# A change to a kernel

A Trainium2 kernel in Tile. Each change is traced through the code before it is run; then its result is given, and at the end why.

## The inputs

From the reference program:

~~~python
D_MODEL = 1024
BATCH = 1
SEQ = 256
DEPTH = 2
N_MIXERS = 2
HEAD_DIM = 64
A_Q_HEADS = D_MODEL // HEAD_DIM
A_KV_HEADS = A_Q_HEADS // 4
A_GROUP = A_Q_HEADS // A_KV_HEADS
WINDOW = 128
B_HEADS = D_MODEL // HEAD_DIM
BLOCK = 128
REL_BUCKETS = 32
REL_MAX_DIST = 128
D_FF = 2816
EPS = 1e-6
FORGET_BIAS_INIT = 2.0
N_A_LAYERS = (DEPTH + 1) // 2
N_B_LAYERS = DEPTH // 2
A_IN = (A_Q_HEADS + 2 * A_KV_HEADS) * HEAD_DIM
B_IN = 3 * B_HEADS * HEAD_DIM + B_HEADS
kernel_name = 'hybrid_swa_sink_fox_macaron_adaln'
_drawn_inputs = setup_inputs
def setup_inputs(seed: int = 0) -> dict:
    key = jax.random.key(seed)
    ks = jax.random.split(key, 20)
    D = D_MODEL
    def nrm(k, shape, s):
        return jax.random.normal(k, shape, jnp.float32) * s
    return {
        'x': nrm(ks[0], (BATCH, SEQ, D), 1.0),
        'c': nrm(ks[1], (BATCH, D), 1.0),
        'ada_w': nrm(ks[2], (DEPTH, D, 9 * D), 0.5 * D ** -0.5),
        'ada_b': nrm(ks[3], (DEPTH, 9 * D), 0.02),
        'norm_g': 1.0 + nrm(ks[4], (DEPTH, 3, D), 0.02),
        'ffn_w13': nrm(ks[5], (DEPTH, 2, D, 2 * D_FF), D ** -0.5),
        'ffn_w2': nrm(ks[6], (DEPTH, 2, D_FF, D), D_FF ** -0.5),
        'rel_bias': nrm(ks[7], (REL_BUCKETS, A_Q_HEADS), 0.5),
        'swa_w_in': nrm(ks[8], (N_A_LAYERS, D, A_IN), D ** -0.5),
        'swa_w_out': nrm(ks[9], (N_A_LAYERS, A_Q_HEADS * HEAD_DIM, D), (A_Q_HEADS * HEAD_DIM) ** -0.5),
        'swa_q_g': 1.0 + nrm(ks[10], (N_A_LAYERS, HEAD_DIM), 0.02),
        'swa_k_g': 1.0 + nrm(ks[11], (N_A_LAYERS, HEAD_DIM), 0.02),
        'swa_sink': nrm(ks[12], (N_A_LAYERS, A_Q_HEADS), 0.5),
        'fox_w_in': nrm(ks[13], (N_B_LAYERS, D, B_IN), D ** -0.5),
        'fox_w_out': nrm(ks[14], (N_B_LAYERS, B_HEADS * HEAD_DIM, D), (B_HEADS * HEAD_DIM) ** -0.5),
        'fox_b_f': FORGET_BIAS_INIT + nrm(ks[15], (N_B_LAYERS, B_HEADS), 0.1),
        'fox_q_g': 1.0 + nrm(ks[16], (N_B_LAYERS, HEAD_DIM), 0.02),
        'fox_k_g': 1.0 + nrm(ks[17], (N_B_LAYERS, HEAD_DIM), 0.02),
    }
def setup_inputs(seed=0):
    import zlib
    import numpy as np
    out = dict(_drawn_inputs(seed))
    spreads = {}
    factors = {'norm_g': 7.525,
     'swa_q_g': 8.0,
     'swa_k_g': 8.0,
     'swa_sink': 32.004,
     'fox_b_f': 39.192,
     'fox_q_g': 8.0,
     'fox_k_g': 8.0}
    for name, (base, spread) in spreads.items():
        noise = np.random.default_rng([zlib.crc32(name.encode()), seed]).standard_normal(out[name].shape)
        drawn = base * np.exp(spread * noise) if base else spread * noise
        out[name] = __import__('jax').numpy.asarray(drawn.astype(out[name].dtype))
    for name, factor in factors.items():
        out[name] = (out[name] * factor).astype(out[name].dtype)
    return out
~~~

## The kernel

This version passes the check below. Parts that the changes do not touch are left out, as marked.

~~~python
import bisect
import heapq
import math
import numpy as np
import concourse.bass as bass
import concourse.tile as tile
from concourse import bass_isa, mybir
F32 = mybir.dt.float32
F32R = mybir.dt.float32r
AF = mybir.ActivationFunctionType
ALU = mybir.AluOpType
PSUM = bass.MemoryType.PSUM
DRAM = bass.MemoryType.DRAM
P = 128
W = 1024
D = 1024
KT = D // P
S = 256
DFF = 2816
CH = 256
NST = 4
NCH = DFF // CH
HD = 64
NH = 16
BIG = 1.0e30
EPS = 1e-6
TAIL = 4
PACE = [(0.2, 0.95)] + [(0.0, 0.95)] * 5
WINDOW = 40e3
HOLD = 600.0
DMARG = 1368.476
BOTH = 1
AHEAD = (3, 3)
LAG = (3, 2)
NZ = (4, 2, 4, 2)
HOOK = (0, 0)
ALT = 800.0
TC = {}
# ... lines 39 to 64 left out
class Base:
    def __init__(self, pool, shape, dtype, tag, bufs, name):
        self.pool, self.shape, self.dtype, self.tag, self.bufs, self.name = pool, shape, dtype, tag, bufs, name
        self.tile, self.left, self.done, self.key, self.held = None, 0, 0.0, None, False
        self.writer, self.readers = {}, {}
        free = math.prod(shape[1:])
        self.grain = 1 if free <= 64 else 32
    def real(self):
        if self.tile is None:
            kw = {} if self.bufs is None else {"bufs": self.bufs}
            self.tile = self.pool.tile(self.shape, self.dtype, tag=self.tag, name=self.name, **kw)
        return self.tile
class View:
    def __init__(self, base, p, cols, steps):
        self.base, self.p, self.cols, self.steps = base, p, cols, steps
    @property
    def shape(self):
        return (self.p[1] - self.p[0], *self.cols.shape)
    def real(self):
        r = self.base.real()
        for f in self.steps:
            r = f(r)
        return r
    def _with(self, f, p=None, cols=None):
        return View(self.base, p or self.p, self.cols if cols is None else cols, self.steps + [f])
    def __getitem__(self, key):
        k = key if isinstance(key, tuple) else (key,)
        p = self.p
        if k[0] != slice(None):
            p = (self.p[0] + (k[0].start or 0), self.p[0] + k[0].stop)
        return self._with(lambda r: r[key], p, self.cols[k[1:]])
    def rearrange(self, pattern, **sizes):
        return self._with(lambda r: r.rearrange(pattern, **sizes), None, _rearranged(self.cols, pattern, sizes))
    def bitcast(self, dt):
        return self._with(lambda r: r.bitcast(dt))
    def unsqueeze(self, d):
        return self._with(lambda r: r.unsqueeze(d), None, np.expand_dims(self.cols, d - 1))
    def to_broadcast(self, shape):
        return self._with(lambda r: r.to_broadcast(shape), None, np.broadcast_to(self.cols, shape[1:]))
    def custom(self, f):
        return self._with(f)
    def cells(self):
        g = self.base.grain
        cc = {int(c) // g for c in np.unique(self.cols)}
        halves = [h for h in range(2) if self.p[0] < 64 * h + 64 and self.p[1] > 64 * h]
        return [(h, c) for h in halves for c in cc]
class Pool:
    def __init__(self, rec, real, bufs, psum=False):
        self.rec, self.real, self.bufs, self.psum = rec, real, bufs, psum
    def tile(self, shape, dtype, tag=None, name=None, bufs=None):
        b = Base(self.real, shape, dtype, tag or name, bufs, name)
        b.key = (id(self), b.tag)
        b.psum = self.psum
        self.rec.slots[b.key] = bufs or self.bufs
        self.rec.bases.append(b)
        cols = np.arange(math.prod(shape[1:])).reshape(shape[1:])
        return View(b, (0, shape[0]), cols, [])
# ... lines 122 to 125 left out
    def __init__(self, rec, name, real):
        self.rec, self.name, self.real = rec, name, real
    def __getattr__(self, method):
        return lambda *a, **k: self.rec.add(self.name, self.real, method, a, k)
class Recorder:
    def __init__(self):
        self.ops, self.bases, self.slots, self.pe, self.releases = [], [], {}, 0.0, []
        self.bg, self.urgent, self.paced, self.marks = False, None, None, []
    def add(self, eng, real, method, a, k):
# ... lines 135 to 140 left out
        o.start = None
        o.eng, o.deps, o.succ, o.n, o.bg, o.urgent, o.bytes = eng, {}, [], len(self.ops), self.bg, self.urgent, 0
        o.dur = self.cost(eng, method, out, ins, k, o)
        o.alts, o.port = {eng: (o.dur, o.emit)}, self.shares_port(eng, method, out, a, k)
# ... lines 145 to 147 left out
        o.bases = list({id(v.base): v.base for v in outs + ins}.values())
        dep = lambda q: q is not None and q is not o and o.deps.__setitem__(q.n, q)
        for v in ins:
            b = v.base
            for c in v.cells():
                dep(b.writer.get(c))
                b.readers.setdefault(c, {})[eng] = o
            if b.psum and eng != "PE":
                dep(b.writer.get("pe"))
                b.readers.setdefault("pe", {})[eng] = o
        for v in outs:
            b = v.base
            for c in v.cells():
                dep(b.writer.get(c))
                for q in b.readers.pop(c, {}).values():
                    dep(q)
                b.writer[c] = o
            if b.psum and eng == "PE":
                dep(b.writer.get("pe"))
                for q in b.readers.pop("pe", {}).values():
                    dep(q)
                b.writer["pe"] = o
# ... lines 170 to 176 left out
    def call(real, method, a, k):
        un = lambda v: v.real() if isinstance(v, View) else v
        return lambda: getattr(real, method)(*[un(v) for v in a], **{n: un(v) for n, v in k.items()})
    def also(self, o, engine, method, *a, **k):
        ins = [v for v in (*a[0 if "out" in k else 1:], *(v for n, v in k.items() if n not in ("out", "accum_out")))
               if isinstance(v, View)]
        dur = self.cost(engine.name, method, k.get("out", a[0] if a else None), ins, k, o)
        o.alts[engine.name] = dur, self.call(engine.real, method, a, k)
    @staticmethod
    def shares_port(eng, method, out, a, k):
        if eng == "POOL":
            return method not in ("memset", "dma_start")
        if eng != "DVE":
            return False
        n = sum(isinstance(v, View) and not v.base.psum for v in (k.get("in0"), k.get("in1")))
        return n == 2 or method in ("tensor_scalar", "tensor_copy") and not any(
            isinstance(v, View) and v.base.psum for v in (out, *a, k.get("in0")))
    @staticmethod
    def cost(eng, method, out, ins, k, o):
        n = out.cols.size if isinstance(out, View) else 1
        psum = any(v.base.psum for v in ins)
        if method == "dma_start":
            d = out if isinstance(out, View) else ins[0]
# ... lines 200 to 209 left out
        if eng == "ACT":
            return 0.8333 * n + (51 if psum else 94) + 93 * scalars
        if eng == "POOL":
            if k.get("op") == ALU.pow:
# ... lines 214 to 219 left out
        if method in ("tensor_tensor_reduce", "scalar_tensor_tensor"):
            scalars -= "accum_out" in k
        fast = method in ("tensor_scalar", "tensor_copy") and not psum
        return (0.52 if fast else 1.0417) * n + 68 + 60 * scalars
    def run(self, window=None):
        LAT = {("PE", "PE"): 0, ("ACT", "ACT"): 60, ("DVE", "DVE"): 127, ("POOL", "DVE"): 60, ("POOL", "ACT"): 75,
               ("POOL", "POOL"): 20, ("ACT", "PE"): 262, ("DVE", "PE"): 230, ("DVE", "ACT"): 128,
               ("ACT", "DVE"): 131, ("DVE", "POOL"): 155, ("ACT", "POOL"): 159}
        lat = lambda q, o: 975 if q.bytes else LAT.get((q.eng, o.eng), 198 if "PE" in (q.eng, o.eng) else 140)
        window = window or WINDOW
        ops = self.ops
        end = self.pe
# ... lines 232 to 260 left out
        def fits(o):
            need = {}
            for b in o.bases:
                if not b.held:
                    need[b.key] = need.get(b.key, 0) + 1
                    ahead = 0
                    for z in order[b.key]:
                        if z is b or ahead >= free[b.key]:
                            break
                        ahead += not z.held
# ... lines 271 to 282 left out
        for o in ops:
            o.wait, o.ready = len(o.deps), 0.0
            if not o.wait:
                heapq.heappush(pending, (0.0, o.n))
        def finish(o, t, end):
# ... lines 288 to 299 left out
            for s in o.succ:
                s.wait -= 1
                s.ready = max(s.ready, o.end + lat(o, s))
                if not s.wait:
                    heapq.heappush(pending, (s.ready, s.n))
                    heapq.heappush(events, s.ready)
        while len(done) < len(ops):
            if not events:
                raise RuntimeError("no instruction can be issued")
            t = heapq.heappop(events)
            while events and events[0] <= t:
                heapq.heappop(events)
            while pending and pending[0][0] <= t:
                o = ops[heapq.heappop(pending)[1]]
                for e in o.alts:
                    bisect.insort(avail[e], (o.due, o.n))
            while self.releases and self.releases[0][0] <= t:
                free[heapq.heappop(self.releases)[1]] += 1
            for e in engines:
                while busy[e] <= t:
                    pick = None
                    off = max(0.0, t - pes[low].at)
                    soon = [ops[n] for r, n in pending if r < t + 2600 and ops[n].eng == e] if HOLD and e != "PE" else ()
                    for i, (due, n) in enumerate(avail[e][:60]):
                        o = ops[n]
                        if e == "PE" and o.at > pes[low].at + window:
                            break
                        if o.bytes and e == "SP" and len(flight) >= 8 and flight[-8] > t:
                            break
                        if o.port and port["DVE" if e == "POOL" else "POOL"] > t:
                            continue
                        if fits(o):
                            if e != o.eng:
                                dur = o.alts[e][0]
                                back = busy[o.eng] - t
                                for d2, n2 in avail[o.eng]:
                                    if n2 == n or back > 1e4:
                                        break
                                    back += ops[n2].dur
                                if t + dur > t + max(back, 0) + o.dur + ALT:
                                    continue
                            if any(p.ready < t + o.dur and p.due < o.due and p.due + off + HOLD < t + o.dur
                                   for p in soon):
                                break
                            pick = i
                            break
                    if pick is None:
                        break
                    o = ops[avail[e].pop(pick)[1]]
                    if len(o.alts) > 1:
                        for z in o.alts:
                            if z != e:
# ... lines 352 to 354 left out
                    busy[e] = t + o.dur
                    if o.port and e in port:
                        port[e] = busy[e]
                    if e == "PE":
                        while t >= tick + 3413.3:
                            cold = active < 1400
                            active = 0.0
# ... lines 362 to 373 left out
                    heapq.heappush(events, busy[e])
                    while low < len(pes) - 1 and pes[low].start is not None:
                        low += 1
                    finish(o, t, o.end)
# ... lines 378 to 381 left out
def build(tc, nc, ap, out):
    from contextlib import ExitStack
    with ExitStack() as ctx:
        rec = Recorder()
        _build(ctx, rec, tc, nc, ap, out)
        with tc.manual_schedule():
            rec.run()
def _build(ctx, rec, tc, nc, ap, out):
    def pool(name, bufs, **kw):
        return Pool(rec, ctx.enter_context(tc.tile_pool(name=name, bufs=bufs, **kw)), bufs, kw.get("space") == PSUM)
    cp = pool("cp", 1)
    wp = pool("wp", 39)
    bp = pool("bp", 10)
    sp = pool("sp", 8)
    tp = pool("tp", 4)
    mp = pool("mp", 1)
    ps = pool("ps", 8, space=PSUM)
    dr = pool("dr", 1, space=DRAM)
    V, A, G = Engine(rec, "DVE", nc.vector), Engine(rec, "ACT", nc.scalar), Engine(rec, "POOL", nc.gpsimd)
    T, Q = Engine(rec, "PE", nc.tensor), Engine(rec, "SP", nc.sync)
    def psum():
        return ps.tile([P, 512], F32, tag="ps", name="ps")
    def pacc():
        return ps.tile([P, 512], F32, tag="ps", name="pa")
    gate = mp.tile([P, D], F32, name="gate")
# ... lines 407 to 410 left out
    x = [cp.tile([P, D], F32, name=f"x{h}") for h in range(2)]
# ... lines 412 to 414 left out
    colb = cp.tile([P, 2, 9, KT], F32, name="colb")
    A.dma_start(colb, ap["colb"])
    colb1 = cp.tile([P, 2, 3, KT], F32, name="colb1")
    gcol = cp.tile([P, 6, KT], F32, name="gcol")
    A.dma_start(gcol, ap["gcol"])
    ident = cp.tile([P, P], F32, name="ident")
# ... lines 421 to 423 left out
    mhalf = cp.tile([P, 8], F32, name="mhalf")
    G.memset(mhalf, -0.5)
    ones = cp.tile([P, P], F32, name="ones")
    G.memset(ones, 1.0)
    rec.urgent = -60e3
    A.activation(crow, crow, AF.Silu)
    cb = cp.tile([P, D], F32, name="cb")
    for i in range(2):
        pc = psum()
        T.matmul(pc, ones[0:1, :], crow[:, i * 512 : i * 512 + 512], start=True, stop=True)
        A.copy(cb[:, i * 512 : i * 512 + 512], pc)
    rec.urgent = None
    V.tensor_scalar(out=colb1, in0=colb.rearrange("p l (s m) k -> p l s m k", m=3).custom(lambda r: r[:, :, :, 1, :]),
                    scalar1=1.0, scalar2=None, op0=ALU.add)
    qkg = cp.tile([P, 2, 2], F32, name="qkg")
    sink = cp.tile([P, NH], F32, name="sink")
    msink = cp.tile([P, NH], F32, name="msink")
    bfb = cp.tile([P, NH], F32, name="bfb")
    def small_inputs():
        G.dma_start(qkg, ap["qkg"])
        V.tensor_scalar(out=qkg[:, :, 0], in0=qkg[:, :, 0], scalar1=HD ** -0.5, scalar2=None, op0=ALU.mult)
        G.dma_start(sink, ap["sink"].to_broadcast([P, NH]))
        V.tensor_scalar(out=msink, in0=sink, scalar1=-1.0, scalar2=None, op0=ALU.mult)
        G.dma_start(bfb, ap["bf"].to_broadcast([P, NH]))
    def load(src):
        t = wp.tile([P, W], F32, tag="w", name="wraw")
        t = t[:, : src.shape[-1]]
        Q.dma_start(t, src)
        return t
    def split(raw):
        n = raw.shape[-1]
        hi = wp.tile([P, W], F32R, tag="w", name="whi")[:, :n]
        lo = wp.tile([P, W], F32R, tag="w", name="wlo")[:, :n]
        A.copy(hi, raw)
        V.tensor_tensor(out=lo, in0=raw, in1=hi.bitcast(F32), op=ALU.subtract)
        return hi, lo
    plan = []
    def piece(name, *idx):
        a = ap[name]
        for t in idx:
            a = a[t]
        plan.extend((name, a[t]) for t in range(a.shape[0]))
    def plan_ffn(l, f):
        for c in range(NCH):
            if l + f > 0:
                piece("w13b", 2 * l + f - 1, c)
            elif c >= NST:
                piece("w13a", c - NST)
            piece("w2", l, f, c)
# ... lines 473 to 484 left out
    def weights(name, n):
        pieces = plan[used[0] : used[0] + n]
        used[0] += n
        assert all(p[0] in name for p in pieces)
        return [split(load(p[1])) for p in pieces]
    def mm3(o, st, mv, start, stop):
        sh, sl = st
        mh, ml = mv
        T.matmul(o, sh, mh, start=start, stop=False)
        T.matmul(o, sh, ml, start=False, stop=False)
        T.matmul(o, sl, mh, start=False, stop=stop)
    def dot(raw, acc):
        V.scalar_tensor_tensor(out=raw, in0=raw, scalar=1.0, in1=cb, op0=ALU.mult, op1=ALU.mult, accum_out=acc)
    def new_mod():
        return [tp.tile([P, KT], F32, tag=f"mod{i}", name=f"mod{i}", bufs=2) for i in range(3)]
    def mod_finish(l, m, t, k=slice(0, KT)):
        if m % 3 != 1:
            V.tensor_tensor(out=t[:, k], in0=t[:, k], in1=colb[:, l, m, k], op=ALU.add)
        elif k.stop - k.start == 1:
            V.scalar_tensor_tensor(out=t[:, k], in0=t[:, k], scalar=colb1[:, l, m // 3, k],
                                   in1=gcol[:, 3 * l + m // 3, k], op0=ALU.add, op1=ALU.mult)
        else:
            V.tensor_tensor(out=t[:, k], in0=t[:, k], in1=colb1[:, l, m // 3, k], op=ALU.add)
            V.tensor_tensor(out=t[:, k], in0=t[:, k], in1=gcol[:, 3 * l + m // 3, k], op=ALU.mult)
    def ada(l, m, t):
        for k in range(KT):
            dot(load(ap["ada"][l, m, k]), t[:, k : k + 1])
            yield
        mod_finish(l, m, t)
        if m % 3 == 2:
            sc = dr.tile([KT, P], F32, name=f"gsc{l}{m}")
            pt = psum()
            T.transpose(pt[:KT, 0:P], t, ident)
            g = tp.tile([KT, P], F32, tag="grow", name="grow", bufs=1)
            A.copy(g, pt[:KT, 0:P])
            Q.dma_start(sc, g)
            row = sc.custom(lambda r: bass.AP(tensor=r.tensor, offset=r.offset, ap=[[0, P], [1, D]]))
            Q.dma_start(gate, row)
    def new_hT():
        return [[wp.tile([P, 4, S], F32R, tag="w", name=f"hT{i}{j}") for j in range(2)] for i in range(2)]
    def hTk(hT, k, tok):
        return hT[0][k // 4][:, k % 4, tok], hT[1][k // 4][:, k % 4, tok]
    def residual(h, accs, gs, dhs, n):
        for dh in dhs:
            for a in range(0, 512, n):
                c = slice(dh * 512 + a, dh * 512 + a + n)
                t = bp.tile([P, 512], F32, tag="b", name="t")[:, :n]
                V.scalar_tensor_tensor(out=t, in0=gate[:, c], scalar=gs, in1=accs[dh][:, a : a + n],
                                       op0=ALU.mult, op1=ALU.mult)
                V.tensor_tensor(out=x[h][:, c], in0=x[h][:, c], in1=t, op=ALU.add)
                yield c
    def rstd(h):
        ss = tp.tile([P, 2], F32, tag="ss", name="ss")
        for dh in range(2):
            c = slice(dh * 512, dh * 512 + 512)
            t = bp.tile([P, 512], F32, tag="b", name="t")
            A.activation(t, x[h][:, c], AF.Square, scale=1.0 / 32.0, accum_out=ss[:, dh : dh + 1])
        u = tp.tile([P, 1], F32, tag="u", name="u")
        V.tensor_scalar(out=u, in0=ss[:, 0:1], scalar1=ss[:, 1:2], scalar2=EPS, op0=ALU.add, op1=ALU.add)
        rs = tp.tile([P, 1], F32, tag="rs", name="rs")
        G.tensor_tensor(out=rs, in0=u, in1=mhalf[:, 0:1], op=ALU.pow)
        return rs
    def norm(h, eng=None):
        rs = rstd(h)
        xn = []
        for dh in range(2):
            c = slice(dh * 512, dh * 512 + 512)
            t = bp.tile([P, 512], F32, tag="b", name="xn")
            if eng is A:
                A.activation(t, x[h][:, c], AF.Copy, scale=rs)
            else:
                V.tensor_scalar(out=t, in0=x[h][:, c], scalar1=rs, scalar2=None, op0=ALU.mult)
            xn.append(t)
        return xn
    def norm_T(h, xn, mod, hT):
        for dh in range(2):
            pt = psum()
            t = bp.tile([P, 512], F32, tag="b", name="hnat")
            for j in range(4):
                T.transpose(pt[:, j * P : j * P + P], xn[dh][:, j * P : j * P + P], ident)
            for j in range(4):
                k = 4 * dh + j
                jj = slice(j * P, j * P + P)
                if dh:
                    V.tensor_scalar(out=t[:, jj], in0=pt[:, jj], scalar1=mod[1][:, k : k + 1],
                                    scalar2=mod[0][:, k : k + 1], op0=ALU.mult, op1=ALU.add)
                else:
                    A.activation(t[:, jj], pt[:, jj], AF.Identity, scale=mod[1][:, k : k + 1],
                                 bias=mod[0][:, k : k + 1])
            tv = t.rearrange("p (a b) -> p a b", a=4)
            hi = hT[0][dh][:, :, h * P : h * P + P]
            lo = hT[1][dh][:, :, h * P : h * P + P]
            A.copy(hi, tv)
            V.tensor_tensor(out=lo, in0=tv, in1=hi.bitcast(F32), op=ALU.subtract)
    def start(hT):
        xn = [norm(0), norm(1, A)]
        xT = []
        for g in range(2):
            t = wp.tile([P, 4, S], F32, tag="w", name="xT")
            for h in range(2):
                pt = psum()
                for j in range(4):
                    T.transpose(pt[:, j * P : j * P + P], xn[h][g][:, j * P : j * P + P], ident)
                A.copy(t[:, :, h * P : h * P + P], pt.rearrange("p (a b) -> p a b", a=4))
            xT.append(t)
        banks = [[pool_() for _ in range(2)] for pool_ in (pacc, pacc, psum, psum)]
        mod = new_mod()
        def modulated(k):
            for m in range(2):
                dot(load(ap["ada"][0, m, k]), mod[m][:, k : k + 1])
                mod_finish(0, m, mod[m], slice(k, k + 1))
            t = sp.tile([P, S], F32, tag="s", name="h0")
            o = V.tensor_scalar(out=t, in0=xT[k // 4][:, k % 4, :], scalar1=mod[1][:, k : k + 1],
                                scalar2=mod[0][:, k : k + 1], op0=ALU.mult, op1=ALU.add)
            rec.also(o, A, "activation", t, xT[k // 4][:, k % 4, :], AF.Identity, scale=mod[1][:, k : k + 1],
                     bias=mod[0][:, k : k + 1])
            hi, lo = hTk(hT, k, slice(0, S))
            A.copy(hi, t)
            V.tensor_tensor(out=lo, in0=t, in1=hi.bitcast(F32), op=ALU.subtract)
        modulated(0)
        for k in range(KT):
            w = [split(load(ap["w13s"][k, i])) for i in range(NST // 2)]
            if k + 1 < KT:
                modulated(k + 1)
            for c in range(NST):
                a = (c % 2) * 512
                for h in range(2):
                    mm3(banks[c][h], hTk(hT, k, slice(h * P, h * P + P)),
                        (w[c // 2][0][:, a : a + 512], w[c // 2][1][:, a : a + 512]), k == 0, k == KT - 1)
        return banks
    def ffn(l, f, hT, pre, nT, hook, last, nb=2, tail=TAIL):
        w13 = lambda c: weights("w13a" if l + f == 0 else "w13b", 4)
        def gated(pt):
            g = sp.tile([P, 256], F32, tag="s", name="sil")
            A.activation(g, pt[:, 0:256], AF.Silu)
            V.tensor_tensor(out=g, in0=g, in1=pt[:, 256:512], op=ALU.mult)
            return g
        def finish_b(g, h, gT):
            tok = slice(h * P, h * P + P)
            pt2 = psum()
            for ft in range(2):
                T.transpose(pt2[:, ft * P : ft * P + P], g[:, ft * P : ft * P + P], ident)
            pv = pt2[:, 0:256].rearrange("p (a b) -> p a b", a=2)
            A.copy(gT[:, 0, :, tok], pv)
            V.tensor_tensor(out=gT[:, 1, :, tok], in0=pv, in1=gT[:, 0, :, tok].bitcast(F32), op=ALU.subtract)
        def chunk_b(w, h):
            pt = psum()
            tok = slice(h * P, h * P + P)
            for k in range(KT):
                hi, lo = w[k // 2]
                cc = slice((k % 2) * 512, (k % 2) * 512 + 512)
                mm3(pt, hTk(hT, k, tok), (hi[:, cc], lo[:, cc]), k == 0, k == KT - 1)
            return pt
        def chunk_a(w, gT, ft):
            pt = psum()
            for gu in range(2):
                for k in range(KT):
                    hi, lo = w[k // 2]
                    a = (k % 2) * 512 + gu * 256 + ft * P
                    mm3(pt[:, gu * 256 : gu * 256 + 256], (hi[:, a : a + P], lo[:, a : a + P]),
                        hTk(hT, k, slice(0, S)), k == 0, k == KT - 1)
            g = sp.tile([P, 256], F32, tag="s", name="sil")
            A.activation(g, pt[:, 0:256], AF.Silu)
            V.tensor_tensor(out=g, in0=g, in1=pt[:, 256:512], op=ALU.mult)
            A.copy(gT[:, 0, ft, :], g)
            V.tensor_tensor(out=gT[:, 1, ft, :], in0=g, in1=gT[:, 0, ft, :].bitcast(F32), op=ALU.subtract)
        accs = []
        def down(c, w, gT, halves, dhs=(0, 1)):
            if not accs:
                accs.extend([pacc() for _ in range(2)] for _ in range(2))
            for h in halves:
                tok = slice(h * P, h * P + P)
                for ft in range(2):
                    for dh in dhs:
                        cc = slice(dh * 512, dh * 512 + 512)
                        mm3(accs[h][dh], (gT[:, 0, ft, tok], gT[:, 1, ft, tok]), (w[ft][0][:, cc], w[ft][1][:, cc]),
                            c == 0 and ft == 0, c == NCH - 1 and ft == 1)
        pend, late = [], []
        gTs = lambda: wp.tile([P, 2, 2, S], F32R, tag="w", name="gT")
        first = len(pre)
        if pre:
            for c in range(first):
                gT = gTs()
                rec.bg = True
                for h in range(2):
                    late.append((gated(pre[c][h]), h, gT))
                rec.bg = False
                pend.append([c, None, gT])
        else:
            first = nb
            wb = []
            for c in range(nb):
                wb.append(weights("w13b", 4))
                pend.append([c, weights("w2", 2), gTs()])
            pts = [[chunk_b(wb[c], 0)] for c in range(nb - 1)]
            nT[1]()
            pts.append([chunk_b(wb[nb - 1], 0)])
            for c in range(nb):
                finish_b(gated(pts[c][0]), 0, pend[c][2])
                pts[c].append(chunk_b(wb[c], 1))
            late = [(gated(pts[c][1]), 1, pend[c][2]) for c in range(nb)]
        for c in range(first, NCH):
            if c > first or not pre:
                w = w13(c)
            else:
                for q in pend:
                    q[1] = weights("w2", 2)
                w = w13(c)
            gT = gTs()
            if l + f == 0 and c == 6:
                small_inputs()
                swa_table()
            for ft in range(2):
                chunk_a(w, gT, ft)
                while late and (ft == 1 or len(late) > 2):
                    finish_b(*late.pop(0))
            pend.append([c, weights("w2", 2), gT])
            keep = max(1, tail - (NCH - 1 - c))
            while len(pend) > keep:
                down(*pend.pop(0), (0, 1))
        for h in range(2):
            for dhs in ((0,), (1,)) if last and h == 1 else ((0, 1),):
                for i, q in enumerate(pend):
                    if h == 1 and i == HOOK[0] and not last:
                        hook()
                    down(*q, (h,), dhs)
                yield h, accs[h], dhs
    PTs, vts = [], []
    def zeroed(nv, npt):
        vts.clear()
        PTs.clear()
        for n in range(max(nv, npt)):
            for tiles, m, na, c in ((vts, nv, 4, slice(HD, 2 * HD)), (PTs, npt, 2, slice(0, P))):
                if n < m:
                    t = wp.tile([P, W], F32R, tag="w", name="zeroed")
                    G.memset(t.bitcast(F32).rearrange("p (a c) -> p a c", a=na)[:, :, c], 0.0)
                    tiles.append(t)
    def qk_norm(pj, nqk):
        sq = bp.tile([P, 512], F32, tag="b", name="sq")
        A.activation(sq[:, : nqk * HD], pj[:, : nqk * HD], AF.Square, scale=1.0 / 8.0)
        ss = tp.tile([P, 8], F32, tag="qss", name="qss")
        V.tensor_reduce(out=ss[:, :nqk], in_=sq[:, : nqk * HD].rearrange("p (a b) -> p a b", b=HD),
                        axis=mybir.AxisListType.X, op=ALU.add)
        V.tensor_scalar(out=ss[:, :nqk], in0=ss[:, :nqk], scalar1=EPS, scalar2=None, op0=ALU.add)
        rs = tp.tile([P, 8], F32, tag="qrs", name="qrs")
        G.tensor_tensor(out=rs[:, :nqk], in0=ss[:, :nqk], in1=mhalf[:, :nqk], op=ALU.pow)
        return rs
    def vt_of(g):
        return vts[g % len(vts)].rearrange("p (i t c) -> p i t c", i=2, t=2)[:, :, :, 0:192]
    def evac_v(src, vt, h):
        def o(i):
            return vt[:, i, h, :].rearrange("p (a c) -> p a c", a=3).custom(lambda r: r[:, 0:3:2, :])
        hi, lo = o(0), o(1)
        A.copy(hi, src)
        V.tensor_tensor(out=lo, in0=src, in1=hi.bitcast(F32), op=ALU.subtract)
    def evac_qk(pt, g, o):
        A.activation(o[:, 0, :], pt, AF.Copy, scale=g)
        V.scalar_tensor_tensor(out=o[:, 1, :], in0=pt, scalar=g, in1=o[:, 0, :].bitcast(F32),
                               op0=ALU.mult, op1=ALU.subtract)
        return o
    def project(w, hT, ncol, h):
        pj = psum()
        tok = slice(h * P, h * P + P)
        for k in range(KT):
            hi, lo = w[k // 2]
            cc = slice((k % 2) * ncol, (k % 2) * ncol + ncol)
            mm3(pj[:, :ncol], hTk(hT, k, tok), (hi[:, cc], lo[:, cc]), k == 0, k == KT - 1)
        return pj
    def scores(head, e, qT, kT, m0, m1, sinks):
        pS = psum()
        r = slice(e * HD, e * HD + HD)
        for h in range(2):
            tok = slice(h * P, h * P + P)
            mm3(pS[:, h * 256 : h * 256 + 256], (qT[r, 0, tok], qT[r, 1, tok]), (kT[r, 0, :], kT[r, 1, :]), True, True)
        t = bp.tile([P, 512], F32, tag="b", name="t")
        nm = tp.tile([P, 2], F32, tag="nm", name="nm")
        den = tp.tile([P, 2], F32, tag="den", name="den")
        init = msink[:, head : head + 1] if sinks else 3.0e38
        segs = ((0, 128, m0), (128, 384, m1))
        for h, (a, b, m) in enumerate(segs):
            V.tensor_tensor_reduce(out=t[:, a:b], in0=pS[:, h * 256 : h * 256 + b - a], in1=m, scale=-1.0,
                                   scalar=init, op0=ALU.add, op1=ALU.min, accum_out=nm[:, h : h + 1])
        for h, (a, b, m) in enumerate(segs):
            A.activation(t[:, a:b], t[:, a:b], AF.Exp, scale=-1.0, bias=nm[:, h : h + 1],
                         accum_out=den[:, h : h + 1])
        if sinks:
            es = tp.tile([P, 2], F32, tag="es", name="es")
            A.activation(es, nm, AF.Exp, bias=sink[:, head : head + 1])
            V.tensor_tensor(out=den, in0=den, in1=es, op=ALU.add)
        V.reciprocal(den, den)
        for h, (a, b, m) in enumerate(segs):
            V.tensor_scalar(out=t[:, a:b], in0=t[:, a:b], scalar1=den[:, h : h + 1], scalar2=None, op0=ALU.mult)
        return t
    def values(head, e, t, vt, po, OT):
        pT = pacc()
        for j, a in enumerate((256, 0, 128)):
            T.transpose(pT[:, j * P : j * P + P], t[:, a : a + P], ident)
        PT = PTs[head % len(PTs)].rearrange("p (a b) -> p a b", a=2)
        A.copy(PT[:, 0, 128:512], pT[:, 0:384])
        V.tensor_tensor(out=PT[:, 1, 128:512], in0=pT[:, 0:384], in1=PT[:, 0, 128:512].bitcast(F32), op=ALU.subtract)
        for kt in range(2):
            mv = slice(256, 512) if kt == 0 else slice(0, 256)
            vc = slice(e * HD, e * HD + P)
            mm3(po[:, 0:256], (vt[:, 0, kt, vc], vt[:, 1, kt, vc]), (PT[:, 0, mv], PT[:, 1, mv]),
                e == 0 and kt == 0, e == 1 and kt == 1)
        if e == 1:
            hp = head // 2
            if hp % 4 == 0:
                for i in range(2):
                    OT[i].append(wp.tile([P, 4, S], F32R, tag="w", name=f"OT{i}"))
            hi, lo = OT[0][hp // 4][:, hp % 4, :], OT[1][hp // 4][:, hp % 4, :]
            A.copy(hi, po[:, 0:256])
            V.tensor_tensor(out=lo, in0=po[:, 0:256], in1=hi.bitcast(F32), op=ALU.subtract)
    def attend(project_group, ngroups, maps, OT, sinks, ahead, middle):
        first = [project_group(g) for g in range(BOTH)]
        for it in first:
            next(it)
        middle()
        ready = [next(it) for it in first]
        for g in range(BOTH, ahead):
            ready.append(list(project_group(g))[1])
        lag, po, head = [], [None], 0
        def run(item):
            if item[1] == 0:
                po[0] = pacc()
            values(item[0], item[1], item[2], item[3], po[0], OT)
        for g in range(ngroups):
            for qT, kT, vt in ready[g]:
                for e in range(2):
                    m0, m1 = maps(head)
                    t = scores(head, e, qT, kT, m0, m1, sinks)
                    lag.append((head, e, t, vt))
                    if len(lag) > LAG[not sinks]:
                        run(lag.pop(0))
                    head += 1
            if g + ahead < ngroups:
                ready.append(list(project_group(g + ahead))[1])
        for it in lag:
            run(it)
    def wout(src, OT, hook):
        ws = weights(src, 8)
        accs = [[pacc() for _ in range(2)] for _ in range(2)]
        for h in range(2):
            tok = slice(h * P, h * P + P)
            for hp in range(8):
                if h == 1 and hp == HOOK[1]:
                    hook()
                hi, lo = ws[hp]
                for dh in range(2):
                    cc = slice(dh * 512, dh * 512 + 512)
                    mm3(accs[h][dh], (OT[0][hp // 4][:, hp % 4, tok], OT[1][hp // 4][:, hp % 4, tok]), (hi[:, cc], lo[:, cc]), hp == 0, hp == 7)
            yield h, accs[h], (0, 1)
    def new_OT():
        return [[], []]
    relsc = []
    def swa_table():
        oh = bp.tile([32, 384], F32, tag="b", name="oh")
        Q.dma_start(oh, ap["onehot"])
        rb = tp.tile([32, NH], F32, tag="rb", name="rb", bufs=1)
        Q.dma_start(rb, ap["rel"])
        neg = bp.tile([NH, 384], F32, tag="b", name="neg")
        Q.dma_start(neg, ap["negmask"])
        pt = psum()
        T.matmul(pt[:NH, :384], rb, oh, start=True, stop=True)
        r = bp.tile([NH, 384], F32, tag="b", name="r")
        V.tensor_tensor(out=r, in0=pt[:NH, :384], in1=neg, op=ALU.add)
        sc = dr.tile([32, NH * 384], F32, name="relsc")
        Q.dma_start(sc.custom(lambda r: r.rearrange("b (h u) -> h b u", h=NH)), r.unsqueeze(1).to_broadcast([NH, 32, 384]))
        relsc.append(sc)
    def swa_maps():
        sc = relsc[0]
        M = []
        for g in range(4):
            m = wp.tile([P, 4, 256], F32, tag="w", name="relM")
            for a in range(4):
                src = sc.custom(lambda r, g=g, a=a: bass.AP(
                    tensor=r.tensor, offset=r.offset + g * 4 * 384 + 127 - 32 * a,
                    ap=[[NH * 384 - 1, 32], [384, 4], [1, 256]]))
                Q.dma_start(m[32 * a : 32 * a + 32], src)
            M.append(m)
        return M
    def swa(hT, nT):
        OT = new_OT()
        M = []
        def group(g):
# ... lines 870 to 874 left out
            a, b = (wp.tile([P, W], F32R, tag="w", name="qkv") for _ in range(2))
            part = lambda t, c: t[:, c : c + 512].rearrange("p (i s) -> p i s", i=2)
            vt = vt_of(g)
            for h in range(2):
                if h == 1:
                    yield
                pj = project(w, hT, 384, h)
                rs = qk_norm(pj, 5)
                qn = sp.tile([P, 256], F32, tag="s", name="qn")
                V.tensor_tensor(out=qn.rearrange("p (a b) -> p a b", b=HD),
                                in0=pj[:, 0:256].rearrange("p (a b) -> p a b", b=HD),
                                in1=rs[:, 0:4].unsqueeze(2).to_broadcast([P, 4, HD]), op=ALU.mult)
                kn = sp.tile([P, 256], F32, tag="s", name="kn")
                V.tensor_scalar(out=kn[:, 0:128].rearrange("p (a b) -> p a b", b=HD),
                                in0=pj[:, 256:320].unsqueeze(1).to_broadcast([P, 2, HD]),
                                scalar1=rs[:, 4:5], scalar2=None, op0=ALU.mult)
                evac_v(pj[:, 320:384].unsqueeze(1).to_broadcast([P, 2, HD]), vt, h)
                for p2 in range(2):
# ... lines 893 to 899 left out
    def fox_maps(fl):
        b16 = bfb.unsqueeze(1).to_broadcast([P, 2, NH])
        t16 = lambda n: tp.tile([P, 2, NH], F32, tag=n, name=n, bufs=1)
        z, e, u, r, lf = t16("fz"), t16("fe"), t16("fu"), t16("fr"), t16("lf")
        V.tensor_tensor(out=z, in0=fl, in1=b16, op=ALU.add)
        V.tensor_scalar(out=r, in0=z, scalar1=-1.0, scalar2=None, op0=ALU.mult)
        V.tensor_tensor(out=e, in0=z, in1=r, op=ALU.min)
        A.activation(e, e, AF.Exp)
        V.tensor_scalar(out=u, in0=e, scalar1=1.0, scalar2=None, op0=ALU.add)
        A.activation(lf, u, AF.Ln)
        V.scalar_tensor_tensor(out=r, in0=u, scalar=-1.0, in1=e, op0=ALU.add, op1=ALU.subtract)
        V.reciprocal(u, u)
        V.tensor_tensor(out=r, in0=r, in1=u, op=ALU.mult)
        V.tensor_tensor(out=lf, in0=lf, in1=r, op=ALU.subtract)
        V.scalar_tensor_tensor(out=lf, in0=z, scalar=0.0, in1=lf, op0=ALU.min, op1=ALU.subtract)
        tri = bp.tile([P, 256], F32, tag="b", name="tri")
        Q.dma_start(tri, ap["tri"])
        pt = psum()
        T.matmul(pt[:, 0:16], tri[:, 0:128], lf[:, 0, :], start=True, stop=True)
        T.matmul(pt[:, 16:32], tri[:, 128:256], lf[:, 0, :], start=True, stop=False)
        T.matmul(pt[:, 16:32], tri[:, 0:128], lf[:, 1, :], start=False, stop=True)
        F = t16("F")
        V.tensor_copy(F, pt[:, 0:32].rearrange("p (a b) -> p a b", a=2))
        pt2 = psum()
        T.matmul(pt2[:NH, 0:256], lf[:, 0, :], tri, start=True, stop=True)
        pt3 = psum()
        T.matmul(pt3[:NH, 0:128], lf[:, 1, :], tri[:, 0:128], start=True, stop=True)
        nF = bp.tile([NH, 256], F32, tag="b", name="nF")
        nF1 = bp.tile([NH, 128], F32, tag="b", name="nF1")
        V.tensor_scalar(out=nF, in0=pt2[:NH, 0:256], scalar1=-1.0, scalar2=None, op0=ALU.mult)
        V.tensor_scalar(out=nF1, in0=pt3[:NH, 0:128], scalar1=-1.0, scalar2=None, op0=ALU.mult)
        V.tensor_tensor(out=nF[:, 128:256], in0=nF[:, 128:256], in1=nF1, op=ALU.add)
        sc = dr.tile([NH, 256], F32, name="foxsc")
        Q.dma_start(sc, nF)
        M0, M1 = [], []
        for g in range(4):
            if g % 2 == 0:
                m0 = wp.tile([P, 8, P], F32, tag="w", name="M0")
                M0.append(m0)
            m = wp.tile([P, 4, 256], F32, tag="w", name="M1")
            src = sc.custom(lambda r, g=g: bass.AP(tensor=r.tensor, offset=r.offset + g * 1024,
                                                   ap=[[0, P], [256, 4], [1, 256]]))
            Q.dma_start(m, src)
            hs = slice(g * 4, g * 4 + 4)
            mg = m0[:, (g % 2) * 4 : (g % 2) * 4 + 4, :]
            G.tensor_tensor(out=mg, in0=m[:, :, 0:128],
# ... lines 946 to 952 left out
    def fox(hT, nT):
        OT = new_OT()
        fl = tp.tile([P, 2, NH], F32, tag="fl", name="fl", bufs=1)
        M = []
        def group(j):
# ... lines 958 to 962 left out
            a = wp.tile([P, W], F32R, tag="w", name="qk")
            part = lambda c: a[:, c : c + 512].rearrange("p (i s) -> p i s", i=2)
            vt = vt_of(j)
            for h in range(2):
                if h == 1:
                    yield
                pj = project(w, hT, n, h)
                if j == 0:
                    V.tensor_copy(fl[:, h, :], pj[:, 384:400])
                rs = qk_norm(pj, 4)
                qn = sp.tile([P, 256], F32, tag="s", name="qn")
                V.tensor_tensor(out=qn.rearrange("p (a b) -> p a b", b=HD),
                                in0=pj[:, 0:256].rearrange("p (a b) -> p a b", b=HD),
                                in1=rs[:, 0:4].unsqueeze(2).to_broadcast([P, 4, HD]), op=ALU.mult)
                evac_v(pj[:, 256:384].rearrange("p (a b) -> p a b", b=HD), vt, h)
                for p2 in range(2):
# ... lines 979 to 986 left out
    def mods(i):
        l, s = subs[i]
        jobs = [(l, 3 * s + 2)]
        if i + 1 < len(subs):
            l2, s2 = subs[i + 1]
            jobs += [(l2, 3 * s2 + 1), (l2, 3 * s2)]
# ... lines 993 to 996 left out
        for l2, m in jobs:
            for _ in ada(l2, m, mod[m % 3]):
                n += 1
                rec.paced = i, n / (8 * len(jobs))
        rec.paced = None
        return mod
    hT = new_hT()
    pre, nT = start(hT), ()
    for i, (l, s) in enumerate(subs):
        last = i == len(subs) - 1
        mod = mods(i)
        xn, hN = [], None if last else new_hT()
        nN = [lambda h=h, hN=hN, xn=xn, mod=mod: norm_T(h, xn[h], mod, hN) for h in range(2)]
        hook = (lambda: None) if last else nN[0]
        if s == 1:
            gen = wout("fwout" if l else "swout", (fox if l else swa)(hT, nT), hook)
        else:
            gen = ffn(l, s // 2, hT, pre, nT, hook, last)
            pre = ()
        for h, accs, dhs in gen:
            for c in residual(h, accs, 1.0 if s == 1 else 0.5, dhs, 256 if len(dhs) == 1 else 512):
                if last:
                    Q.dma_start(out[h][:, c], x[h][:, c])
            if not last:
                xn.append(norm(h))
        hT, nT = hN, nN
def _layout(inputs):
    import numpy as np
# ... lines 1025 to 1027 left out
    a["c"] = f["c"]
    a["ada"] = f["ada_w"].transpose(0, 2, 1).reshape(2, 9, KT, P, D)
    a["colb"] = f["ada_b"].reshape(2, 9, KT, P).transpose(3, 0, 1, 2)
    a["gcol"] = f["norm_g"].reshape(6, KT, P).transpose(2, 0, 1)
    w13 = (f["ffn_w13"].reshape(4, 4, 2, P, 2, NCH, CH).transpose(0, 5, 1, 3, 2, 4, 6).reshape(4, NCH, 4, P, W))
    a["w13a"], a["w13b"] = w13[0, NST:], w13[1:]
    ws = f["ffn_w13"][0, 0].reshape(KT, P, 2, NCH, CH).transpose(0, 3, 1, 2, 4)[:, :NST]
    a["w13s"] = ws.reshape(KT, NST // 2, 2, P, 2 * CH).transpose(0, 1, 3, 2, 4).reshape(KT, NST // 2, P, W)
    a["w2"] = f["ffn_w2"].reshape(2, 2, NCH, 2, P, D)
    a["rel"] = f["rel_bias"]
# ... lines 1038 to 1067 left out
def kernel(**inputs):
    import concourse.bacc as bacc
    from concourse.bass_utils import run_bass_kernel_spmd
    arrays = _layout(inputs)
    nc = bacc.Bacc("TRN2", target_bir_lowering=False, num_devices=1)
    aps = {n: nc.dram_tensor(f"in_{n}", a.shape, mybir.dt.from_np(a.dtype), kind="ExternalInput").ap()
           for n, a in arrays.items()}
    out = nc.dram_tensor("out_y", (2, P, D), F32, kind="ExternalOutput").ap()
    with tile.TileContext(nc, **TC) as tc:
        build(tc, nc, aps, out)
    r = run_bass_kernel_spmd(nc, [{f"in_{n}": a for n, a in arrays.items()}], core_ids=[0])
    return r.results[0]["out_y"].reshape(1, S, D)
~~~

## The check

Each version is built for the chip and then run in the instruction-level simulator with its race detector on. The run must end, and the outputs must be finite and agree with the reference within bounds. A version can fail by a data race, a semaphore race, a deadlock, NaN or inf, wrong values, a read of memory that it has not written, or a refusal by the build. The simulator fills memory that was never written with NaN and refuses most reads of bytes that still belong to an earlier tile. Tile gives a tile its slot at its first write; tiles of one tag take their slots in the order in which the code first writes them, while other ready work may be reordered; a deadlock over slots is found when the kernel is built. The race detector takes semaphore waits and drains, with what follows from them, as order. Queue order serves between TensorE's matmuls and transposes, except in the row-tile case below; on another engine it does not order a compute instruction's write after an earlier compute instruction's read, whatever the distance. It also counts as data races, when nothing orders them, two engines on one PSUM bank and 32-partition quadrant, reads included; two matmuls from different row tiles of one tiling mode into one bank and quadrant; and two Pool instructions in which different Q7 cores both read or both write the same 16 partitions, the cores being counted from each operand's start partition. A wait on an engine's compute instruction covers its earlier compute instructions. Most reads of SBUF or PSUM bytes last written under another tensor's name are refused, padding included.

## Change 1, to the kernel above

~~~diff
--- before.py
+++ after.py
@@ -635,19 +635,6 @@
                 cc = slice((k % 2) * 512, (k % 2) * 512 + 512)
                 mm3(pt, hTk(hT, k, tok), (hi[:, cc], lo[:, cc]), k == 0, k == KT - 1)
             return pt
-        def chunk_a(w, gT, ft):
-            pt = psum()
-            for gu in range(2):
-                for k in range(KT):
-                    hi, lo = w[k // 2]
-                    a = (k % 2) * 512 + gu * 256 + ft * P
-                    mm3(pt[:, gu * 256 : gu * 256 + 256], (hi[:, a : a + P], lo[:, a : a + P]),
-                        hTk(hT, k, slice(0, S)), k == 0, k == KT - 1)
-            g = sp.tile([P, 256], F32, tag="s", name="sil")
-            A.activation(g, pt[:, 0:256], AF.Silu)
-            V.tensor_tensor(out=g, in0=g, in1=pt[:, 256:512], op=ALU.mult)
-            A.copy(gT[:, 0, ft, :], g)
-            V.tensor_tensor(out=gT[:, 1, ft, :], in0=g, in1=gT[:, 0, ft, :].bitcast(F32), op=ALU.subtract)
         accs = []
         def down(c, w, gT, halves, dhs=(0, 1)):
             if not accs:
@@ -694,14 +681,17 @@
             if l + f == 0 and c == 6:
                 small_inputs()
                 swa_table()
-            for ft in range(2):
-                chunk_a(w, gT, ft)
-                while late and (ft == 1 or len(late) > 2):
+            for h in range(2):
+                pt = chunk_b(w, h)
+                while late and h == 0:
                     finish_b(*late.pop(0))
+                late.append((gated(pt), h, gT))
             pend.append([c, weights("w2", 2), gT])
             keep = max(1, tail - (NCH - 1 - c))
             while len(pend) > keep:
                 down(*pend.pop(0), (0, 1))
+        while late:
+            finish_b(*late.pop(0))
         for h in range(2):
             for dhs in ((0,), (1,)) if last and h == 1 else ((0, 1),):
                 for i, q in enumerate(pend):
~~~

### Trace

1. The diff, hunk by hunk.
   - Hunk 1 deletes `chunk_a`. It used one bank per `ft` (feature-major), one `s` tile per `ft`, and wrote `gT[:, 0, ft, :]` and `gT[:, 1, ft, :]` directly.
   - Hunk 2a replaces the `ft` loop with a loop over token halves `h`. It touches `chunk_b(w, h)` (one `ps` bank), `finish_b` (one `ps` bank, writes `gT`), `gated` (one `s` tile) and the list `late`.
   - Hunk 2b drains `late` after the chunk loop, ahead of the tail `down` calls.

2. Is any caller of `chunk_a` left? Its only printed call was `chunk_a(w, gT, ft)`, replaced in the same diff. `chunk_b`, `gated` and `finish_b` are all defined inside `ffn` above the loop, and the tuple `(gated(pt), h, gT)` matches `finish_b(g, h, gT)`.

3. Does `chunk_b` read the weight layout correctly for both piece names? `_layout` builds w13 as `(4, NCH, 4, P, W)`, with W ordered as k-in-pair, gate/up, 256 features. `cc = slice((k % 2) * 512, ... + 512)` therefore takes gate columns 0..255 and up columns 256..511 of row block k. Both `w13a = w13[0, NST:]` and `w13b = w13[1:]` come from that same array. The result `pt` is [128 tokens, 512], and `gated` applies Silu to 0:256 and multiplies by 256:512, so the halves agree.

4. Shapes in `finish_b`: `g` is [128 tokens, 256 features]. Two transposes put feature block ft at `pt2[:, ft*P : ft*P+P]`, as features by tokens. `pv` is [P, 2, 128], and `gT[:, 0, :, tok]` is [P, 2, 128]. `down` uses `gT[:, 0, ft, tok]` as stationary [features, tokens] against `w[ft]`. Feature ft*128+p of the chunk meets row p of w2 piece ft, which matches `w2` reshaped to (NCH, 2, P, D). The values are those the removed block produced.

5. Is each half of `gT` recorded as written before `down` reads it? A reader recorded first would get no dependency. The case with `pre` has first = 4, and `late` holds 8 entries (chunks 0..3, both halves).
   - c=4, h=0: `chunk_b`, then all 8 are finished, then (4,0) is appended. h=1: `chunk_b`, no finish, (4,1) appended. `pend` is 0..4, keep = max(1, 4-6) = 1, so `down` runs for 0, 1, 2, 3. All of these have been finished.
   - c=7: h=0 finishes (6,0) and (6,1). `pend` is 6, 7 with keep = 1, so `down(6)` runs, which is complete.
   - c=8: keep = 2, `pend` is 7, 8, no `down`. c=9: keep = 3, none. c=10: keep = 4, `pend` is 7..10, none. At c=10, h=0 finishes chunk 9, and `late` ends as (10,0), (10,1).
   
   The chunk just computed is never popped, because keep is at least 1.

6. Chunk 10 is read by the tail `down(*q, (h,), dhs)`. The new `while late: finish_b(*late.pop(0))` stands before that loop, so both halves of `gT(10)` have recorded writers. Had it stood after, the tail would read unwritten bytes; its position rules that out.

7. The case without `pre` has first = nb = 2. Half 0 of chunks 0 and 1 is finished inside the `else` block, and `late` holds their halves 1. At c=2, h=0 both are finished; `pend` is 0, 1, 2, keep = 1, and `down(0)`, `down(1)` follow. `nT[1]()` is called before the first half-1 `chunk_b`, so both token halves of `hT` have writers before the loop.

8. Slots of tag `s` (8 bufs). With `pre`, the 8 gated tiles fill all of them. The next `s` tile is now `gated(pt)` for (4,0), recorded after all 8 `finish_b` calls. Each older tile's last readers are its two transposes, which allocate no `s` tile and do not depend on the new one. In steady state three are live at most: chunk c-1 leaves two, which are finished before (c,0) is gated, then (c,1) is added. No cycle arises here.

9. Banks of tag `ps` (8). In sub-layer 0 the eight `pre` banks are full when `pt` for (4,0) wants one. Its release comes from `gated(pre[0][0])`, recorded earlier on ACT and DVE and depending only on finished accumulation. Code order is then pt(4,0), eight pt2, pt(4,1), then the four `accs`. From there four banks are pinned and four circulate. Each pt frees after `gated`, each pt2 after the `lo` subtraction. Taken in code order, every request can be met. Is a release ever behind a later bank? The (c,1) gate needs only an `s` slot, whose release needs pt2 banks from transposes recorded earlier. So no.

10. Slots of tag `w` (39). `gT(c)` is now first written in `finish_b`, one chunk later, after w2(c) and w13(c+1). At the tail the live set is hT 4, w2 for 7..9 12, gT 7..9 3, w13(10) 8, w2(10) 4, gT(10) 1: 32 plus raws. The set held at the peak is not enlarged, since w13 is still released after the chunk's last matmul and w2 and gT still die in `down`. The late first write of gT(10) follows w2(10), whose loads do not wait on gT(10); w13(10) frees after `chunk_b` half 1, so a slot comes. How `order` is formed is partly left out, so nothing is concluded from it.

11. Ordering and PSUM conflicts. In a pt bank ACT reads 0:256, and DVE reads 256:512 with `in0=g`, written by that ACT instruction, so ACT and DVE are ordered. In pt2 DVE reads `gT[:, 0, :, tok]`, written by the ACT copy of the same `pv`, so the two readers are again ordered. The "pe" key makes every non-PE reader depend on the bank's last PE write. All matmuls span 128 rows, so there is a single row tile. Tile supplies the semaphores.

12. Accumulation flags: `chunk_b` is one group of 24 matmuls over 512 columns, starting at k == 0 and stopping at k == 7. This removes the two-groups-per-bank arrangement of `chunk_a`. The Trainium skill's PSUM page says a start flag clears written-bits over the whole bank; with one group per bank nothing else is open there. The two transposes in pt2 each overwrite their own columns and nothing accumulates, so clearing bits is harmless. An output of 512 fp32 columns is exactly one bank, which that page allows.

13. Operand legality: DVE `gated` has one PSUM input and one SBUF input; the `lo` subtraction likewise. The page forbids only a second PSUM tensor input. The ACT copy from PSUM to an F32R SBUF tile is ordinary. Transposes take F32 `g` with F32 `ident` into an F32 bank.

14. Weighing: no fault was followed to a failure. The riskiest new access is the tail `down` on `gT(10)`, closed by the added `while late: finish_b(*late.pop(0))`. The residual risk is a slot stall in the recorder's scheduler, part of which is unseen; code order is feasible for every tag examined. The forecast is that the version will pass.

Verdict before the run: it passes the check (chance of passing: 92 in 100).

### Result

The version passed the check. It also gave the right result on a Trainium2 chip.

## Why change 1 passed

A near version read memory that it had not written, or went out of bounds:

~~~text
RuntimeError: Attempt to read data for sbuf tensor gT_758 (id: 167) accessed memory that's potentially conflicting with
  - wraw_529 (line 75, 
~~~

From that version to this one:

~~~diff
--- before.py
+++ after.py
@@ -684,5 +684,5 @@
             for h in range(2):
                 pt = chunk_b(w, h)
-                while late and (len(late) < 4 or len(late) > 6 - 2 * h):
+                while late and h == 0:
                     finish_b(*late.pop(0))
                 late.append((gated(pt), h, gT))
~~~

It holds because `down` must be recorded after every `finish_b` that writes the `gT` it reads. `add` takes a reader's dependency from `b.writer.get(c)`, so a read recorded first gets none. The tightest place is the sub-layer with `pre`: `late` starts with 8 entries (chunks 0 to 3, two halves), and at c = 4, with keep = 1, `down` runs for chunks 0 to 3. `while late and h == 0:` empties all 8 before (4,0) is appended. Later trips finish both halves of c-1 at h = 0, and the added `while late:` after the loop finishes chunk 10.

The near version's condition pops 2 at h = 0 (8 to 6), appends, pops 3 at h = 1 (7 to 4), and appends. Five entries remain: (2,1), (3,0), (3,1), (4,0), (4,1). `down(2)` and `down(3)` are then recorded while half 1 of gT(2) and all of gT(3) have no writer. The message fits: a read of `gT_758` found bytes last belonging to `wraw_529`, and both use tag "w". It does not say which chunk `gT_758` is; at c = 5, 6 and 7, `down(4)`, `down(5)` and `down(6)` are recorded too early in the same way. Without `pre`, `late` never reaches 4 there, so that path is unaffected. The ordering rule comes from the code; the refusal of stale bytes comes from the check. The near version on a chip: not run.

The trace in hindsight. Step 5 decided it: it popped `late` by hand and compared it with `keep`. Step 6 closed chunk 10.

Step 8 miscounts: "three are live at most"; by its own order the two of c-1 are finished before (c,0) is gated, so two are live in code order. Step 9 leaves out the bank that the gate transpose in `ada` takes: `mods(i)` runs before the body of `ffn`, so that `pt` is requested while the eight `pre` banks are full and before any `gated` call is recorded. "Taken in code order, every request can be met" is therefore false there; `gated` has to run ahead of that transpose. Step 11 is false in "All matmuls span 128 rows": `ones[0:1, :]` spans one, `rb` 32, and `scores` 64; it is true of the new matmuls.

Step 10's 32 recounts, but "not enlarged" was asserted, and "`zeroed` tiles are placed in unseen lines of `mods`" was a wrong guess: no printed line calls `zeroed`, and its calls stand in left-out lines of `group` in `swa` and in `fox`. The slot order rested on left-out lines of `run`. The pass settles the slot doubt for this build, and the chip run gave the right values.

To carry over. When a change defers producers through a queue, simulate the queue's length at each consumer, above all on the path that starts with a backlog, and check that each producer is recorded before its reader and that the leftovers are drained before the tail.
